# A change to a kernel

A Trainium2 kernel in raw Bass. Each change is traced through the code before it is run; then its result is given, and at the end why.

## The inputs

From the reference program:

~~~python
D_MODEL = 1024
BATCH = 1
SEQ = 512
DEPTH = 1
DEC_BATCH = 8
DEC_SEQ = 4
PAST_LEN = 4096
PAGE_SIZE = 128
HEAD_DIM = 64
NSA_HEADS = 8
NSA_KV_GROUPS = 2
NSA_REP = NSA_HEADS // NSA_KV_GROUPS
NSA_N_BRANCH = 3
CMP_BLOCK = 32
CMP_STRIDE = 16
CMP_SPAN = CMP_BLOCK // CMP_STRIDE
CMP_HIDDEN = 128
SEL_BLOCK = 64
N_SEL = 16
NSA_WINDOW = 512
BLOCKS_PER_PAGE = PAGE_SIZE // SEL_BLOCK
DIL_CONFIGS = ((128, 1), (512, 4), (2048, 16))
N_DIL_GROUPS = 3
DIL_HEADS = 8
SGU_CHUNK = 128
SGU_GROUPS = 8
SGU_WIDTH = SGU_GROUPS * HEAD_DIM
D_FF = 4 * D_MODEL
N_BRANCHES = 3
NSA_Q_W = NSA_HEADS * HEAD_DIM
NSA_KV_W = NSA_KV_GROUPS * HEAD_DIM
DIL_W = DIL_HEADS * HEAD_DIM
COL_SPLITS = (NSA_Q_W, 2 * NSA_N_BRANCH * NSA_KV_W, NSA_N_BRANCH * NSA_HEADS, 3 * N_DIL_GROUPS * DIL_W, 2 * SGU_WIDTH, N_BRANCHES * D_MODEL)
D_IN = sum(COL_SPLITS)
SPLIT_POINTS = tuple(int(c) for c in np.cumsum(COL_SPLITS)[:-1])
BLOCK_Q = 128
SEL_Q_BLOCK = 32
FORCED_SCORE = 1e4
RMS_EPS = 1e-6
~~~

The reference program's inputs, by name, type and shape:

~~~text
x_prompt: float32 [1, 512, 1024]
x_sample: float32 [8, 4, 1024]
cache_cmp_kv: float32 [320, 1, 128, 2, 2, 64]
cache_sel_kv: float32 [320, 1, 128, 2, 2, 64]
cache_win_kv: float32 [8, 1, 512, 2, 2, 64]
cache_dil1_kv: float32 [8, 1, 128, 2, 8, 64]
cache_dil2_kv: float32 [8, 1, 512, 2, 8, 64]
cache_dil3_kv: float32 [8, 1, 2048, 2, 8, 64]
page_table: int32 [8, 32]
norm_mix_g: float32 [1, 1024]
w_in: float32 [1, 1024, 10008]
cmp_pe: float32 [1, 2, 32, 64]
cmp_w1: float32 [1, 2, 2048, 128]
cmp_b1: float32 [1, 2, 128]
cmp_w2: float32 [1, 2, 128, 64]
sgu_ln_g: float32 [1, 512]
sgu_ln_b: float32 [1, 512]
sgu_w: float32 [1, 8, 128, 128]
sgu_b: float32 [1, 8, 128]
w_branch_a: float32 [1, 512, 1024]
w_branch_b: float32 [1, 512, 1024]
w_branch_c: float32 [1, 512, 1024]
w_out: float32 [1, 1024, 1024]
norm_mlp_g: float32 [1, 1024]
w_up: float32 [1, 1024, 4096]
w_down: float32 [1, 4096, 1024]
norm_final_g: float32 [1024]
~~~

## The kernel

This version passes the check below. Parts that the changes do not touch are left out, as marked.

~~~python
from contextlib import ExitStack
import numpy as np
import concourse.bass as bass
from concourse import mybir
F32 = mybir.dt.float32
I32 = mybir.dt.int32
ALU = mybir.AluOpType
ACT = mybir.ActivationFunctionType
AX = mybir.AxisListType
P = 128
D = 1024
KD = D // P
SEQ = 512
B = 8
S = 4
NS = B * S
NT = SEQ + NS
HT = NT // 2
NI = SEQ // P
# ... lines 20 to 22 left out
DH = 64
G = 2
R = 4
SCALE = DH ** -0.5
# ... lines 27 to 30 left out
HID = 128
# ... lines 32 to 37 left out
GELU_C = 0.7978845608028654
GELU_A = 0.044715
RMS_EPS = 1e-6
LN_EPS = 1e-5
RING = 6
UNIT = KD * P
DILK = 128 + 512 + 512
WINS = (128, 512, 2048)
C_ID = 0
C_ONE = C_ID + P
C_EPS = C_ONE + P
# ... lines 49 to 56 left out
C_END = C_TRI + P
# ... lines 58 to 73 left out
    for at, d in ((C_MC, 1), (C_M4, 4), (C_M16, 16)):
# ... lines 75 to 85 left out
    at = np.arange(P)
# ... lines 87 to 111 left out
U_V = 0
# ... lines 113 to 133 left out
    at = 1304 + 4608
# ... lines 135 to 142 left out
    at = 1304 + 4608 + 1024
# ... lines 144 to 180 left out
class Chain:
    def __init__(self, eng, sem):
        self.eng, self.sem, self.n, self.base, self.per = eng, sem, 0, 0, 0
# ... lines 184 to 186 left out
    def link(self, ins):
        self.n += 1
        ins.then_inc(self.sem, 1)
        self.wait()
    def count(self, ins):
        self.n += 1
        ins.then_inc(self.sem, 1)
    def wait(self):
        at = self.base + self.n
        hold(self.eng, self.sem, at)
# ... lines 197 to 208 left out
def trunk(nc, t):
    ctx = ExitStack()
    with ctx:
        def sb(name, shape, stack=ctx, dt=F32):
            return stack.enter_context(nc.sbuf_tensor(name, shape, dt))
        def sem(name):
            return ctx.enter_context(nc.semaphore(name))
        banks = [ctx.enter_context(nc.psum_tensor(f"bank{i}", [P, 512], F32)) for i in range(8)]
        con = sb("con", [P, C_END])
        row = sb("row", [P, R_END])
        norm_g = sb("norm_g", [P, 3, KD])
        hT = sb("hT", [P, KD, NT])
        oaT = sb("oaT", [P, R, NT])
        obT = sb("obT", [P, 4, NT])
        ocT = sb("ocT", [P, 4, NT])
# ... lines 224 to 226 left out
        bgate = sb("bgate", [P, 2, 3])
        ident = con[:, C_ID:C_ID + P]
        ones = con[:, C_ONE:C_ONE + P]
        names = ("const_landed g_landed sq_ready ss_ready std_ready h_ready w_used "
                 "dve_chain act_chain bulk_done out_done store_done".split())
        sm = {n: sem(n) for n in names}
        x_landed = [sem(f"input_landed{k}") for k in range(KD)]
        w_landed = [sem(f"w_landed{i}") for i in range(RING)]
        MET[0] = sm["const_landed"]
        dve_chain = Chain(None, sm["dve_chain"])
        def ring_slot(wr, u):
            return wr[:, u % RING, :]
# ... lines 239 to 243 left out
        def bulk_copies(eng, n):
            for name, b in bulk[sent["n"]:sent["n"] + n]:
                src, dst = t["cache_" + name], t["new_" + name]
# ... lines 247 to 258 left out
        def load_units(sp, wr, u0, n):
            for u in range(u0, u0 + n):
                if u >= RING:
                    sp.wait_ge(sm["w_used"], u - RING + 1)
                sp.dma_start(ring_slot(wr, u), t["w"][u]).then_inc(w_landed[u % RING], 16)
        def unit_landed(eng, u, turn=0, per=0):
            hold(eng, w_landed[u % RING], turn * (per // RING * 16) + 16 * (u // RING + 1))
# ... lines 266 to 275 left out
        bias = sb("bias", [HID, 2], pc)
        xk = sb("xk", [P, KD * NT], pc)
        xT = xk[:, :].rearrange("p (k q) -> p k q", k=KD)
# ... lines 279 to 282 left out
        p1 = ExitStack()
        p12 = ExitStack()
        wr = sb("wring", [P, RING, UNIT], pR)
        PBUF = 3
# ... lines 287 to 290 left out
        att_d = sb("att_d", [P, PBUF, 3], pR)
        qaT = sb("qaT", [P, R, SEQ], p12)
# ... lines 293 to 298 stand in the diff
        gate_t = sb("gate_t", [24, NT], p1)
        uT = att[:, 0:4 * NT].rearrange("p (n q) -> p n q", n=4)
        vn = att[:, 4 * NT:4 * NT + (NI + 1) * 512].rearrange("p (i c) -> p i c", i=NI + 1)
        tmp = att[:, 5 * NT + 2560 - NT:5 * NT + 2560]
        tmp2 = att[:, 5 * NT + 2560:6 * NT + 2560]
        mean = sb("mean", [P, 1], p1)
        var = sb("var", [P, NI + 1], p1)
# ... lines 306 to 314 stand in the diff
        s_tr_read = sem("tr_read")
        s_gexp = sem("gate_tanh")
# ... lines 317 to 323 stand in the diff
        s_ln = sem("ln_centred")
        s_lnv = sem("ln_squares_summed")
        s_std = sem("ln_deviation")
# ... lines 327 to 360 stand in the diff
            for k in range(KD):
                pe.matmul(banks[n % 2][0:m, 0:HT], w[:, k * P:k * P + m], hT[:, k, 0:HT],
                          start=(k == 0), stop=(k == KD - 1))
            for k in range(KD):
# ... lines 365 to 370 stand in the diff
                sp.dma_start(con[:, 0:C_HEAD], t["con"][:, 0:C_HEAD]).then_inc(sm["const_landed"], 16)
# ... lines 372 to 378 stand in the diff
                             ).then_inc(s_sgl, 16)
                sp.dma_start(ln_gb[:, 1, :], t["ln_b"].to_broadcast([P, 512])
# ... lines 381 to 388 stand in the diff
                sp.dma_start(w2[:, :, :], t["w2"]).then_inc(s_cw, 16)
                sp.dma_start(pe_t[:, :, :], t["pe_t"]).then_inc(s_cw, 16)
                sp.dma_start(b1[:, :], t["b1"]).then_inc(s_cw, 16)
                sp.wait_ge(s_t_read, 14)
# ... lines 393 to 416 stand in the diff
                bulk_copies(pool, 5)
            @block.scalar
            def _(act):
                ch = Chain(act, sm["act_chain"])
                for k in range(KD):
# ... lines 422 to 445 stand in the diff
                        act.wait_ge(s_uo, n)
                    else:
                        act.wait_ge(s_lnv, NI + 1)
                    bP, bS = banks[n % 2], banks[2 + n % 2]
                    act.activation(uT[:, n, 0:HT], bP[:, 0:HT], ACT.Copy)
                    act.activation(uT[:, n, HT:NT], bS[:, 0:HT], ACT.Copy)
                    act.activation(tmp[:, 0:HT], bP[:, 0:HT], ACT.Square)
                    act.activation(tmp[:, HT:NT], bS[:, 0:HT], ACT.Square).then_inc(s_t_read, 1)
                    act.wait_ge(s_gel2, 6 + n)
                    act.activation(tmp2[:, :], tmp2[:, :], ACT.Tanh, scale=GELU_C).then_inc(s_gel3, 1)
                act.activation(var[:, :], var[:, :], ACT.Sqrt, scale=1.0 / 512,
                               bias=con[:, C_EPS + 1:C_EPS + 2]).then_inc(s_std, 1)
                for n in range(10):
                    act.wait_ge(sm["w_used"], n + 9)
                    dst = qaT[:, n, :] if n < 4 else kvT[:, n - 4, :]
                    act.activation(dst[:, 0:HT], banks[n % 2][:, 0:HT], ACT.Copy).then_inc(s_t_read, 1)
                act.wait_ge(sm["w_used"], 19)
                act.activation(gate_t[:, 0:HT], banks[0][0:24, 0:HT], ACT.Tanh, scale=0.5)
                act.activation(gate_t[:, HT:NT], banks[2][0:24, 0:HT], ACT.Tanh,
                               scale=0.5).then_inc(s_t_read, 1)
            @block.vector
# ... lines 467 to 477 stand in the diff
                    dve.tensor_tensor(tmp2[0:m, 0:w], tmp2[0:m, 0:w], x, ALU.mult).then_inc(s_gel2, 1)
# ... lines 479 to 488 stand in the diff
                    ch.link(dve.tensor_scalar(v, v, 0.5, None, ALU.mult))
                    ch.link(dve.tensor_reduce(mean[0:m, 0:1], v, AX.X, ALU.add))
                    ch.link(dve.tensor_scalar(mean[0:m, 0:1], mean[0:m, 0:1], 1.0 / 512, None,
                                              ALU.mult))
                    dve.tensor_scalar(v, v, mean[0:m, 0:1], None, ALU.subtract).then_inc(s_ln, 1)
                for n in range(4):
                    dve.wait_ge(s_t_read, 1 + n)
                    inner(uT[:, n, :], P, NT)
                    dve.wait_ge(s_gel3, NI + 2 + n)
                    outer(uT[:, n, :], P, NT).then_inc(s_uo, 1)
                def a_tile(n):
                    dve.wait_ge(sm["w_used"], n + 9)
                    dst = qaT[:, n, :] if n < 4 else kvT[:, n - 4, :]
                    dstS = qaS[:, n, :] if n < 4 else kvS[:, n - 4, :]
                    dve.tensor_copy(dst[:, HT:SEQ], banks[2 + n % 2][:, 0:SEQ - HT])
                    dve.tensor_copy(dstS, banks[2 + n % 2][:, SEQ - HT:HT]).then_inc(s_t_readS, 1)
                a_tile(0)
                dve.wait_ge(s_sgl, 16 * 9)
                dve.wait_ge(s_std, 1)
                ch.link(dve.reciprocal(var[:, :], var[:, :]))
                for i in range(NI + 1):
# ... lines 510 to 514 left out
                    dve.tensor_tensor(v, v, ln_gb[0:m, 1, :], ALU.add).then_inc(s_v_ready, 1)
                    if i == 2:
                        a_tile(1)
                ch.count(dve.tensor_scalar(pt[:, :], pt[:, :], 0, LAST_PAGE, ALU.max, ALU.min))
                for h in range(8):
                    dve.tensor_tensor(wsT[:, h, :], wsT[:, h, :], con[:, C_TRI:C_TRI + P], ALU.mult)
                    last = dve.tensor_tensor(ws4[:, h, :], ws4[:, h, :], row[0:NS, R_SGU:R_SGU + NS],
# ... lines 522 to 526 left out
                for j in range(2):
                    dve.tensor_copy(v_nat[:, j, :, :].rearrange("p i d -> p (i d)"),
                                    banks[6 + j][:, :]).then_inc(s_tr_read, 1)
# ... lines 530 to 568 stand in the diff
                    if n >= 6:
                        pe.wait_ge(s_t_readS, n - 5)
                    last = t_tile(pe, wr, U_U + n, n, m=24 if n == 14 else P)
                    last.then_inc(sm["w_used"], 1)
                pe.wait_ge(s_t_read, 14)
                pe.wait_ge(s_t_readS, 10)
                for j, kv in enumerate((3, 5)):
                    for i in range(NI):
                        last = pe.transpose(banks[6 + j][:, i * P:i * P + P],
                                            kvT[:, kv, i * P:i * P + P], ident)
                last.then_inc(s_tr_ready, 1)
# ... lines 580 to 608 stand in the diff
        s_bias = sem("cmp_bias_summed")
        s_bias2 = sem("cmp_bias_ready")
        s_cx = sem("cmp_rows_ready")
# ... lines 612 to 643 left out
        def hidden_act(act, nseg, hidT, sqT, kv, n0):
            hold(act, s_hid, n0 + kv + 1)
            act.activation(hidT[:, kv, :, 0:nseg],
                           banks[0][:, 0:G * nseg].rearrange("p (g s) -> p g s", g=G),
                           ACT.Identity, bias=bias[:, kv:kv + 1]).then_inc(s_c1, 1)
            hold(act, s_c2, n0 + kv + 1)
            act.activation(sqT[:, kv, :, 0:nseg - 1], hidT[:, kv, :, 0:nseg - 1],
                           ACT.Square).then_inc(s_c3, 1)
        def tanh_act(act, nseg, inT, kv, n0):
            hold(act, s_c4, n0 + kv + 1)
            act.activation(inT[:, kv, :, 0:nseg - 1], inT[:, kv, :, 0:nseg - 1], ACT.Tanh,
                           scale=GELU_C).then_inc(s_c5, 1)
        def join_dve(dve, nseg, hidT, kv, n0):
            hold(dve, s_c1, n0 + kv + 1)
            h = hidT[:, kv, :, 0:nseg - 1]
            dve.tensor_tensor(h, h, banks[1][:, 0:G * nseg].rearrange(
                "p (g s) -> p g s", g=G)[:, :, 1:nseg], ALU.add).then_inc(s_c2, 1)
# ... lines 661 to 772 left out
        def tanh_unit_act(act, b, kv):
            act.wait_ge(s_hi, 2 * b + kv + 1)
            act.activation(hsq[:, :, 0:NC_S], hsq[:, :, 0:NC_S], ACT.Tanh,
                           scale=GELU_C * GELU_A).then_inc(s_ht, 1)
# ... lines 777 to 794 left out
        def project_act(act, b):
# ... lines 796 to 798 left out
            act.activation(vc[0:P - 1, b, 1, :], banks[7][0:P - 1, 256 + P:512], ACT.Copy,
                           scale=0.5).then_inc(s_h2r, 1)
# ... lines 801 to 828 left out
        def flip_short_pe(pe, n):
            r, hh, r0, i, w = place(n)
            pe.wait_ge(s_ptc, 3 * n + 1)
            pe.transpose(banks[2][0:NC_P, 0:P], att_T[n % PBUF][:, 2 * w:2 * w + NC_P],
                         ident).then_inc(s_tp, 1)
# ... lines 834 to 847 left out
        def exps_act(act, n):
# ... lines 849 to 851 left out
            for k, (o, ww) in enumerate(((2 * w, NC_P), (0, w), (w, w))):
                last = act.activation(T[:, o:o + ww], T[:, o:o + ww], ACT.Exp, scale=SCALE,
                                      bias=att_m[:, n % PBUF, k:k + 1],
                                      accum_out=att_d[:, n % PBUF, k:k + 1])
            last.then_inc(s_exp, 1)
        def copies_long_act(act, n):
# ... lines 858 to 860 left out
            for k in range(2):
                act.wait_ge(s_tp, 3 * n + k + 1)
                act.activation(att_pT[n % 2][:, 512 * k:512 * k + w], banks[2 + k][:, 0:w],
                               ACT.Copy).then_inc(s_ptc, 1)
        def copy_short_act(act, n):
            act.wait_ge(s_tp, 3 * n + 3)
            act.activation(att_pT[n % 2][0:NC_P, 1024:1024 + P], banks[2][0:NC_P, 0:P],
                           ACT.Copy).then_inc(s_ptc, 1)
# ... lines 869 to 885 left out
        def norm_dve(dve, ch, n):
# ... lines 887 to 896 left out
            ch.count(dve.tensor_scalar(c, c, d[:, 0:1], None, ALU.mult))
            ch.count(dve.tensor_scalar(T[:, 0:w], T[:, 0:w], d[:, 1:2], None, ALU.mult))
            dve.tensor_scalar(T[:, w:2 * w], T[:, w:2 * w], d[:, 2:3], None,
                              ALU.mult).then_inc(s_prob, 1)
        def turn_out(act, r):
            act.wait_ge(s_pv, NBLK * r + NBLK)
            act.activation(oaT[:, r, 0:SEQ], banks[4][:, :], ACT.Copy).then_inc(s_att, 1)
        with nc.Block() as block:
            @block.sync
            def _(sp):
                for c in range(CHUNKS):
# ... lines 908 to 913 stand in the diff
                hidden_act(act, nsegp, hidp, sqp, 0, 0)
                chunk_act(act, 0)
# ... lines 916 to 920 left out
                act.activation(kcP[:, :], banks[0][:, 0:NC_P], ACT.Copy, scale=0.5)
                act.activation(vcP[:, :], banks[1][0:NC_P, 0:P], ACT.Copy, scale=0.5).then_inc(s_ckr, 1)
# ... lines 923 to 942 left out
            def _(dve):
                ch = dve_chain.on(dve)
                for kv in range(2):
                    for g in range(G):
                        for j2 in range(2):
                            src = kvT[g * DH:g * DH + DH, kv, :].rearrange(
# ... lines 949 to 954 left out
                dve.sem_inc(s_bias2, 1)
# ... lines 956 to 979 left out
            def _(pe):
# ... lines 981 to 1079 left out
        def half_act(act, products):
            for n in products:
# ... lines 1082 to 1097 left out
                act.activation(gst3[:, g % 2, HT * hf:HT * hf + HT], banks[6 + hf][:, 0:HT], ACT.Tanh,
                               scale=0.5).then_inc(s_ev[hf], 1)
# ... lines 1100 to 1198 left out
        def mask3_dve(dve, ch, b, groups):
            t, i, w, wc, first, nt = step_of(b)
            for g in groups:
# ... lines 1202 to 1204 left out
                for hh in range(2):
# ... lines 1206 to 1209 left out
                    ins = dve.tensor_tensor(head(b, hh)[:, at:at + n], banks[bank + hh][:, 0:n], m,
# ... lines 1211 to 1269 left out
            def _(pool):
                bulk_copies(pool, len(bulk) - sent["n"])
            @block.scalar
            def _(act):
                fill = Fill()
                for b in range(-4, STEPS):
                    fill.step(b)
                    half_act(act, fill.take(4))
                    if b >= 0:
                        if b % 4 == 0:
                            for k in range(5):
                                turn_act(act, b, k)
                                half_act(act, fill.take(1))
                        for k in range(flip_groups(b)):
                            flip3_act(act, b, k)
                            half_act(act, fill.take(2))
                        half_act(act, fill.take(2))
                        if b + 1 < STEPS:
                            exp3_act(act, b + 1)
                        values3_act(act, b)
                    elif b == -1:
                        half_act(act, fill.take(14))
                        exp3_act(act, 0)
                    half_act(act, fill.take())
# ... lines 1294 to 1323 left out
            def _(pe):
                fill = Fill()
                for b in range(-4, STEPS):
                    fill.step(b)
                    more = -1 <= b < STEPS - 1
                    if more:
                        scores_ab_pe(pe, b + 1)
                    half_pe(pe, fill.take(4))
                    if b >= 0:
                        if b % 4 == 0:
                            for k in range(5):
                                turn_pe(pe, b, k)
                                half_pe(pe, fill.take(1))
                        for k in range(flip_groups(b)):
                            flip3_pe(pe, b, k)
                            half_pe(pe, fill.take(2))
                            if k == 0 and more:
                                scores_c_pe(pe, b + 1)
                        half_pe(pe, fill.take(2))
                        values3_pe(pe, b)
                    elif b == -1:
                        scores_c_pe(pe, 0)
                        half_pe(pe, fill.take(14))
                    half_pe(pe, fill.take())
# ... lines 1348 to 1813 left out
            def _(sp):
                def load_new(gg):
                    for g in range(3):
                        w = WINS[g]
                        sp.dma_start(dvn[S * g:S * g + S, :, :],
                                     t[f"new_dil{g + 1}"][GB * gg:GB * gg + GB, w - S:w, 512:1024]
                                     .rearrange("b s n -> s b n")).then_inc(s_dn, 16)
                for n in range(NQ):
                    load_quad(sp, mybir.EngineType.SP, 0, n)
                for k in range(2):
                    sp.dma_start(vnew[S * k:S * k + S, :, :], t["scr_v"][:, k, :].rearrange(
                        "(b s) n -> s b n", s=S)).then_inc(s_vn, 16)
                load_new(0)
                for n in range(NQ, len(QUADS)):
                    load_quad(sp, mybir.EngineType.SP, 0, n)
                    if n == SECOND + NQ + 1:
                        sp.wait_ge(s_dvv, 10)
                        load_new(1)
            @block.gpsimd
            def _(pool):
                for n in range(len(QUADS)):
                    load_quad(pool, mybir.EngineType.Pool, 1, n)
# ... lines 1836 to 1954 left out
        th = sb("th", [P, 3, 4 * HT], p6)
# ... lines 1956 to 2025 left out
        def residual_dve(dve, x, p, p1, scale, s_done, base, made, kept, s_last):
            u2, u3 = u7[:, 0, :], u7[:, 1, :]
            def add(out, a):
                if scale == 1.0:
                    ins = dve.tensor_tensor(out, a, out, ALU.add)
                else:
                    ins = dve.scalar_tensor_tensor(out=out, in0=a, scalar=scale, in1=out,
# ... lines 2033 to 2092 left out
        with nc.Block() as block:
            @block.sync
            def _(sp):
                def load_gates(f):
                    for h in range(2):
                        sp.dma_start(gm[:, f % GM, h, :], t["scr_gates"][2 * f + h]
                                     ).then_inc(s_gl[f % GM], 16)
                for x in range(3):
                    load_stream(sp, x)
                for f in range(2):
                    load_gates(f)
                for x in range(3, 6):
                    load_stream(sp, x)
                for f in range(2, GM):
                    load_gates(f)
                for x in range(6, 26):
                    sp.wait_ge(s_bu, x - 5 if x < 18 else 12 + (x - 18) // 2 + 1)
                    load_stream(sp, x)
                    if x < 14:
                        sp.wait_ge(s_br, 4 * (x - 5) + 1)
                        load_gates(x - 2)
                    if x < 14 and x >= 6 + 0:
                        sp.dma_start(x6[:, x - 6, :], t["xT"][:, x - 6, :]).then_inc(s_x6, 16)
            @block.scalar
            def _(act):
                for f in range(4):
                    act.wait_ge(s_bm, 6 * f + 1)
                    if f:
                        act.wait_ge(s_bs, 11 * (f - 1) + 3)
                    act.activation(u7[:, 4, :], prod_bank(f, 1), ACT.Copy).then_inc(s_bk, 1)
                    if f < 3:
                        act.wait_ge(s_bs, 11 * f + 11)
                        squares_act(act, f, 0)
            @block.vector
            def _(dve):
# ... lines 2128 to 2137 left out
                for f in range(12):
                    jp, i = f // 3, f % 3
                    dve.wait_ge(s_gl[f % GM], 16 + 32 * (f // GM + 1))
                    for q, (h, b) in enumerate(((0, 0), (1, 0), (0, 1), (1, 1))):
# ... lines 2142 to 2148 left out
                        if i:
                            dve.wait_ge(s_br, 4 * f + q + 1)
                            ins = dve.tensor_tensor(m, m, g, ALU.add)
# ... lines 2152 to 2221 left out
        rstd = th[:, 0, 0:NT]
# ... lines 2223 to 2273 left out
        with nc.Block() as block:
            @block.sync
            def _(sp):
                for v in range(3, 32):
                    sp.wait_ge(s_u7, v - 2)
                    for x in range(U7 + 2 * v, U7 + 2 * v + 2):
                        load_stream(sp, x)
                for hf in range(2):
                    for m in range(2 if hf == 0 else 4):
                        n = 4 if hf == 0 else 2
                        sp.wait_ge(sm["h_ready"], 3 * KD + KD * hf + n * m + n)
                        sp.dma_start(t["yT"][:, n * m:n * m + n, HT * hf:HT * hf + HT],
                                     hT[:, n * m:n * m + n, HT * hf:HT * hf + HT]
                                     ).then_inc(sm["out_done"], 16)
            @block.scalar
            def _(act):
                def root(n, hf, bank):
                    act.wait_ge(sm["ss_ready"], 2 * n + hf)
                    act.activation(rstd[:, HT * hf:HT * hf + HT], bank[:, 0:HT], ACT.Sqrt,
                                   scale=1.0 / D, bias=con[:, C_EPS:C_EPS + 1]
                                   ).then_inc(sm["std_ready"], 1)
                for hf in range(2):
                    root(1, hf, banks[4 + hf])
                for n, at in enumerate(FIRST):
                    act.wait_ge(s_pr, n + 1) if n < 3 else act.wait_ge(s_u7, 1)
                    act.activation(u7[:, at, :], first_bank(at), ACT.Relu).then_inc(s_ar, 1)
                for i in range(1, 16):
                    act.wait_ge(s_pr, up_made(i, 1))
                    if i > 1:
                        act.wait_ge(s_rd, up_read(i - 1, 2))
                    act.activation(u7[:, 4, :], prod_bank7(i, 1), ACT.Copy).then_inc(s_ar, 1)
                for jp in range(4):
                    act.wait_ge(s_dp, DP + 6 * jp + 1)
                    if jp == 0:
                        act.wait_ge(s_rd, up_read(15, 2))
                    act.activation(u7[:, 4, :], prod_bank7(16 + jp, 1), ACT.Copy).then_inc(s_ar, 1)
                    act.wait_ge(s_dr, DR + 11 * jp + 11)
                    if jp < 3:
                        squares_act(act, jp, 1)
                for hf in range(2):
                    root(2, hf, banks[hf])
            @block.vector
            def _(dve):
# ... lines 2317 to 2371 left out
                for i in range(1, 16):
                    g, k = i // 4, i % 4
                    p = {n: prod_bank7(i, n) for n in ORDER}
                    u2, u3, c1, c2, p1 = (u7[:, n, :] for n in range(5))
# ... lines 2376 to 2429 left out
            def _(pe):
                pair_landed(pe, 0)
                for hf in range(2):
                    for k in range(KD):
                        pe.wait_ge(sm["h_ready"], KD + KD * hf + k + 1)
# ... lines 2435 to 2494 left out
        with nc.Block() as block:
            @block.sync
            def _(sp):
                sp.wait_ge(sm["out_done"], 48 + 16 * 6)
                sp.wait_ge(sm["store_done"], 256)
                sp.wait_ge(sm["bulk_done"], 16 * sent["n"])
_OUTS = [("yT", (P, KD, NT)), ("kvT", (P, 6, SEQ)), ("kvS", (P, 6, NS)), ("dilT", (4, P, 6, SEQ)),
         ("new_win", (B, 512, 256)), ("new_dil1", (B, 128, 1024)), ("new_dil2", (B, 512, 1024)),
         ("new_dil3", (B, 2048, 1024)), ("sgu_v", (NS, 512))]
# ... lines 2504 to 2510 stand in the diff
       ("dil_k12", (B, 4, 2, P, 512)), ("dil_v", (B, P, 9, 512)),
       ("cache_win", (B, 512, 256)), ("cache_dil1", (B, 128, 1024)), ("cache_dil2", (B, 512, 1024)),
       ("cache_dil3", (B, 2048, 1024))]
DEBUG = []
def kernel(x_prompt, x_sample, cache_cmp_kv, cache_sel_kv, cache_win_kv, cache_dil1_kv,
# ... lines 2516 to 2521 left out
    x = np.concatenate([f(x_prompt)[0], f(x_sample).reshape(NS, D)], 0)
    con, row = shape_constants()
    a = {
        "xT": x.reshape(NT, KD, P).transpose(2, 1, 0),
        "con": con, "row": row,
        "norm_g": np.stack([f(norm_mix_g)[0], f(norm_mlp_g)[0], f(norm_final_g)]
# ... lines 2528 to 2530 left out
        "ln_g": f(sgu_ln_g), "ln_b": f(sgu_ln_b),
        "wsT": f(sgu_w)[0].transpose(2, 0, 1),
# ... lines 2533 to 2539 stand in the diff
        "b1": f(cmp_b1)[0].T,
        **sample_caches(f(cache_cmp_kv)[:, 0], f(cache_sel_kv)[:, 0], f(cache_win_kv)[:, 0],
# ... lines 2542 to 2579 left out
~~~

## The check

Each version is built for the chip and then run in the instruction-level simulator with its race detector on. The run must end, and the outputs must be finite and agree with the reference within bounds. A version can fail by a data race, a semaphore race, a deadlock, NaN or inf, wrong values, a read of memory that it has not written, or a refusal by the build. The simulator fills memory that was never written with NaN and refuses most reads of bytes that still belong to an earlier tile.

## Change 1, to the kernel above

~~~diff
--- before.py
+++ after.py
@@ -293,6 +293,8 @@
         kvT = sb("kvT", [P, 6, SEQ], p12)
         v_nat = sb("v_nat", [P, 2, NI, P], p12)
         gate_n = sb("gate_n", [P, NI, 24], p12)
+        newn = sb("newn", [NS, 4, P], p12)
+        gate_s = sb("gate_s", [NS, 24], p12)
         def sq(k):
             return oaT[:, k, :] if k < 4 else obT[:, k - 4, :]
         rstd = sb("rstd", [P, NT], p1)
@@ -306,9 +308,8 @@
         ln_gb = sb("ln_gb", [P, 2, 512], p1)
         wsT = sb("wsT", [P, 8, P], p1)
         ws4 = sb("ws4", [NS, 8, NS], p1)
-        bs = sb("bs", [2, 4, P + NS], p1)
-        half = sb("half", [2, P], p1)
-        newn = sb("newn", [NS, 4, P], p1)
+        bs = sb("bs", [P, 4, P + NS], p1)
+        rcol = sb("rcol", [P, NI + 1], p1)
         s_t_read = sem("t_read")
         s_t_readS = sem("t_readS")
         s_tr_ready = sem("tr_ready")
@@ -317,7 +318,10 @@
         s_gate = sem("gate_ready")
         s_uo = sem("u_ready")
         s_vz = sem("v_bank_ready")
-        s_vz_read = sem("v_bank_read")
+        s_vz_read = sem("v_rows_scaled")
+        s_gel0 = sem("v_rows_squared")
+        s_xg = sem("input_weighted")
+        s_rr = sem("deviations_turned")
         s_gel1 = sem("gelu_square")
         s_gel2 = sem("gelu_inner")
         s_gel3 = sem("gelu_tanh")
@@ -327,34 +331,28 @@
         s_v_ready = sem("v_ready")
         s_ws = sem("spatial_weights_ready")
         s_mix = sem("mixed_ready")
-        s_mix_read = sem("mixed_read")
         s_rows = sem("gate_rows_landed")
         s_scr = sem("scratch_written")
         s_sgl = sem("sgu_landed")
         s_cw = sem("cmp_weights_landed")
         s_stat = sem("rows_written")
-        def rms_act(act, ch, src, sqb, n, rstd, squares=True):
-            for k in range(KD if squares else 0):
-                act.activation(sqb(k), src[:, k, :], ACT.Square).then_inc(sm["sq_ready"], 1)
-            act.wait_ge(sm["ss_ready"], n + 1)
+        def squares_pe(pe, k):
+            pe.wait_ge(sm["sq_ready"], k + 1)
             for hf in range(2):
-                last = act.activation(rstd[:, HT * hf:HT * hf + HT], banks[hf][:, 0:HT], ACT.Sqrt,
-                                      scale=1.0 / D, bias=con[:, C_EPS:C_EPS + 1])
-            last.then_inc(sm["std_ready"], 1)
-        def rms_pe(pe, sqb, n):
-            for k in range(KD):
-                pe.wait_ge(sm["sq_ready"], KD * n + k + 1)
-                for hf in range(2):
-                    last = pe.matmul(banks[hf][:, 0:HT], ones, sqb(k)[:, HT * hf:HT * hf + HT],
-                                     start=(k == 0), stop=(k == KD - 1))
-            last.then_inc(sm["ss_ready"], 1)
-        def rms_dve(dve, ch, src, dst, n, rstd):
-            dve.wait_ge(sm["std_ready"], n + 1)
-            ch.link(dve.reciprocal(rstd[:, :], rstd[:, :]))
-            for k in range(KD):
-                dve.scalar_tensor_tensor(out=dst[:, k, :], in0=src[:, k, :],
-                                         scalar=norm_g[:, n, k:k + 1], in1=rstd[:, :],
-                                         op0=ALU.mult, op1=ALU.mult).then_inc(sm["h_ready"], 1)
+                last = pe.matmul(banks[hf][:, 0:HT], ones, sq(k)[:, HT * hf:HT * hf + HT],
+                                 start=(k == 0), stop=(k == KD - 1))
+            if k == KD - 1:
+                last.then_inc(sm["ss_ready"], 1)
+        ROWS = (NI,) + tuple(range(NI))
+        def rows_of(i):
+            return P if i < NI else NS
+        def v_bank(i):
+            return banks[4 + i] if i < NI else banks[3]
+        def v_product(pe, i, k):
+            m = rows_of(i)
+            return pe.matmul(v_bank(i)[0:m, :], xT[:, k, i * P:i * P + m],
+                             ring_slot(wr, U_V + k // 2)[:, (k % 2) * 512:(k % 2) * 512 + 512],
+                             start=(k == 0), stop=(k == KD - 1))
         def t_tile(pe, wr, u, n, turn=0, per=0, m=P):
             unit_landed(pe, u, turn, per)
             w = ring_slot(wr, u)
@@ -365,6 +363,8 @@
                 last = pe.matmul(banks[2 + n % 2][0:m, 0:HT], w[:, k * P:k * P + m],
                                  hT[:, k, HT:NT], start=(k == 0), stop=(k == KD - 1))
             return last
+        def mix_bank(n):
+            return banks[(1, 4, 5, 0)[n]]
         with nc.Block() as block:
             @block.sync
             def _(sp):
@@ -372,7 +372,9 @@
                 sp.dma_start(norm_g[:, :, :], t["norm_g"]).then_inc(sm["const_landed"], 16)
                 for k in range(KD):
                     sp.dma_start(xT[:, k, :], t["xT"][:, k, :]).then_inc(x_landed[k], 16)
-                load_units(sp, wr, 0, RING)
+                    if k in (0, 3):
+                        load_units(sp, wr, k // 3, 1)
+                load_units(sp, wr, 2, RING - 2)
                 sp.dma_start(con[:, C_HEAD:], t["con"][:, C_HEAD:]).then_inc(s_sgl, 16)
                 sp.dma_start(row[:, :], t["row"]).then_inc(s_sgl, 16)
                 sp.dma_start(ln_gb[:, 0, :], t["ln_g"].to_broadcast([P, 512])
@@ -381,8 +383,9 @@
                              ).then_inc(s_sgl, 16)
                 sp.dma_start(wsT[:, :, :], t["wsT"]).then_inc(s_sgl, 16)
                 sp.dma_start(ws4[:, :, :], t["ws4"]).then_inc(s_sgl, 16)
-                sp.dma_start(bs[:, :, :], t["bs"]).then_inc(s_sgl, 16)
-                sp.dma_start(half[:, :], t["half"]).then_inc(s_sgl, 16)
+                for hh in range(2):
+                    sp.dma_start(bs[hh * DH:hh * DH + DH, :, :],
+                                 t["bs"][hh:hh + 1].to_broadcast([DH, 4, P + NS])).then_inc(s_sgl, 16)
                 sp.dma_start(pt[:, :], t["page_table"]).then_inc(s_sgl, 16)
                 load_units(sp, wr, RING, U_DIL - RING)
                 sp.dma_start(w1[:, :, :, :], t["w1"]).then_inc(s_cw, 16)
@@ -393,24 +396,17 @@
                 sp.wait_ge(s_t_readS, 10)
                 sp.dma_start(t["kvT"], kvT[:, :, :]).then_inc(sm["out_done"], 16)
                 sp.dma_start(t["kvS"], kvS[:, :, :]).then_inc(sm["out_done"], 16)
-                sp.wait_ge(s_gate, 1)
-                for i in range(24):
-                    g, r, c = i // 12, i // 3 % 4, i % 3
-                    sp.dma_start(t["scr_gate"][:, g, :, r:r + 1, c].rearrange("b s o -> o b s"),
-                                 gate_t[i:i + 1, SEQ:NT].rearrange("o (b s) -> o b s", s=S),
-                                 allow_slow_non_contiguous=True).then_inc(s_scr, 16)
-                sp.wait_ge(s_tr_read, 3)
+                sp.wait_ge(s_v_ready, NI + 1)
+                sp.dma_start(t["sgu_v"], vn[0:NS, NI, :]).then_inc(sm["out_done"], 16)
+                sp.wait_ge(s_tr_read, 4)
+                for g in range(G):
+                    sp.dma_start(t["scr_gate"][:, g].rearrange("b s r c -> b s (r c)"),
+                                 gate_s[:, 12 * g:12 * g + 12]).then_inc(s_scr, 16)
                 sp.dma_start(t["scr_v"], newn[:, 0:2, :]).then_inc(s_scr, 16)
                 for i in range(2):
                     for b in range(B):
                         sp.dma_start(t["new_win"][b, 512 - S:512, P * i:P * i + P],
                                      newn[S * b:S * b + S, 2 + i, :]).then_inc(sm["store_done"], 16)
-                sp.wait_ge(s_scr, 16 * 25)
-                sp.dma_start(bgate[:, :, :], t["scr_gate"].rearrange(
-                    "(t j) g s r c -> (j g s r) t c", t=2)).then_inc(s_rows, 16)
-                sp.wait_ge(s_v_ready, NI + 1)
-                sp.dma_start(t["sgu_v"], vn[0:NS, NI, :]).then_inc(sm["out_done"], 16)
-                sp.wait_ge(s_rows, 16)
             @block.gpsimd
             def _(pool):
                 pool.wait_ge(s_sgl, 16 * 9)
@@ -422,24 +418,23 @@
                     act.wait_ge(x_landed[k], 16)
                     act.activation(sq(k), xT[:, k, :], ACT.Square).then_inc(sm["sq_ready"], 1)
                 act.wait_ge(sm["const_landed"], 32)
-                rms_act(act, ch, xT, sq, 0, rstd, squares=False)
-                for i in range(NI + 1):
-                    m = P if i < NI else NS
-                    if i < NI:
-                        act.wait_ge(s_vz, i + 1)
-                    else:
-                        act.wait_ge(sm["w_used"], 4)
+                act.wait_ge(sm["ss_ready"], 1)
+                for hf in range(2):
+                    last = act.activation(rstd[:, HT * hf:HT * hf + HT], banks[hf][:, 0:HT], ACT.Sqrt,
+                                          scale=1.0 / D, bias=con[:, C_EPS:C_EPS + 1])
+                last.then_inc(sm["std_ready"], 1)
+                for i, at in enumerate(ROWS):
+                    m = rows_of(at)
+                    act.wait_ge(s_vz_read, i + 1)
                     if i:
                         act.wait_ge(s_lnv, i)
-                    act.activation(vn[0:m, i, :], banks[4 + i % 2][0:m, :], ACT.Copy)
-                    act.activation(tmp[0:m, 0:512], banks[4 + i % 2][0:m, :],
-                                   ACT.Square).then_inc(s_vz_read, 1)
+                    act.activation(tmp[0:m, 0:512], vn[0:m, at, :], ACT.Square).then_inc(s_gel0, 1)
                     act.wait_ge(s_gel2, i + 1)
                     act.activation(tmp2[0:m, 0:512], tmp2[0:m, 0:512], ACT.Tanh,
                                    scale=GELU_C).then_inc(s_gel3, 1)
                     act.wait_ge(s_ln, i + 1)
-                    act.activation(tmp[0:m, 0:512], vn[0:m, i, :], ACT.Square,
-                                   accum_out=var[0:m, i:i + 1]).then_inc(s_lnv, 1)
+                    act.activation(tmp[0:m, 0:512], vn[0:m, at, :], ACT.Square,
+                                   accum_out=var[0:m, at:at + 1]).then_inc(s_lnv, 1)
                 for n in range(4):
                     act.wait_ge(sm["w_used"], 5 + n)
                     if n:
@@ -467,11 +462,24 @@
             def _(dve):
                 ch = dve_chain.on(dve)
                 dve.wait_ge(sm["const_landed"], 32)
+                ch.count(dve.memset(var[:, :], 1.0))
                 for k in range(KD):
-                    dve.wait_ge(x_landed[k], 16)
-                last = dve.memset(var[:, :], 1.0)
-                ch.count(last)
-                rms_dve(dve, ch, xT, hT, 0, rstd)
+                    dve.wait_ge(sm["sq_ready"], k + 1)
+                    dve.tensor_scalar(xT[:, k, :], xT[:, k, :], norm_g[:, 0, k:k + 1], None,
+                                      ALU.mult).then_inc(s_xg, 1)
+                dve.wait_ge(sm["std_ready"], 1)
+                dve.reciprocal(rstd[:, :], rstd[:, :]).then_inc(s_stat, 1)
+                dve.wait_ge(s_stat, 1)
+                dve.wait_ge(s_xg, KD)
+                def normed(k):
+                    dve.tensor_tensor(hT[:, k, :], xT[:, k, :], rstd[:, :], ALU.mult).then_inc(
+                        sm["h_ready"], 1)
+                for k in range(4):
+                    normed(k)
+                dve.wait_ge(s_rr, 1)
+                turned = banks[2][:, 0:32 * NI + 32].rearrange("p (i c) -> p i c", c=32)
+                ch.count(dve.tensor_copy(rcol[:, 0:NI], turned[:, 0:NI, 0]))
+                ch.link(dve.tensor_copy(rcol[0:NS, NI:NI + 1], turned[0:NS, NI, 0:1]))
                 def inner(x, m, w):
                     ch.link(dve.tensor_scalar(tmp2[0:m, 0:w], tmp[0:m, 0:w], GELU_A, 1.0, ALU.mult,
                                               ALU.add))
@@ -479,10 +487,17 @@
                 def outer(x, m, w):
                     return dve.scalar_tensor_tensor(out=x, in0=tmp2[0:m, 0:w], scalar=1.0, in1=x,
                                                     op0=ALU.add, op1=ALU.mult)
-                for i in range(NI + 1):
-                    m = P if i < NI else NS
-                    v = vn[0:m, i, :]
+                for i, at in enumerate(ROWS):
+                    m = rows_of(at)
+                    v = vn[0:m, at, :]
+                    dve.wait_ge(s_vz, i + 1)
+                    dve.tensor_scalar(v, v_bank(at)[0:m, :], rcol[0:m, at:at + 1], None,
+                                      ALU.mult).then_inc(s_vz_read, 1)
+                    if i == 0:
+                        for k in range(4, KD):
+                            normed(k)
                     dve.wait_ge(s_vz_read, i + 1)
+                    dve.wait_ge(s_gel0, i + 1)
                     inner(v, m, 512)
                     dve.wait_ge(s_gel3, 1 + i)
                     ch.link(outer(v, m, 512))
@@ -530,39 +545,65 @@
                 dve.wait_ge(s_t_read, 15)
                 dve.tensor_scalar(gate_t[:, :], gate_t[:, :], 0.5, 0.5, ALU.mult,
                                   ALU.add).then_inc(s_gate, 1)
+                def mixed(n):
+                    x = (tmp, tmp2)[n % 2][:, 0:512]
+                    dve.wait_ge(s_mix, n + 1)
+                    ch.link(dve.tensor_tensor(
+                        x.rearrange("p (c q) -> p c q", c=NI),
+                        mix_bank(n)[:, :].rearrange("p (c q) -> p c q", c=NI),
+                        bs[:, n, 0:P].unsqueeze(1).to_broadcast([P, NI, P]), ALU.add))
+                    ch.count(dve.scalar_tensor_tensor(out=ocT[:, n, 0:SEQ], in0=x, scalar=0.5,
+                                                      in1=uT[:, n, 0:SEQ], op0=ALU.mult, op1=ALU.mult))
+                for n in range(3):
+                    mixed(n)
                 dve.wait_ge(s_tr_ready, 2)
                 dve.tensor_copy(newn[:, :, :].rearrange("p i d -> p (i d)"),
                                 banks[6][0:NS, :]).then_inc(s_tr_read, 1)
-                dve.tensor_copy(gate_n[:, :, :], banks[7][:, 0:NI * 24].rearrange(
-                    "p (i c) -> p i c", i=NI)).then_inc(s_tr_read, 1)
-                for n in range(4):
-                    dve.wait_ge(s_mix, n + 1)
-                    dve.scalar_tensor_tensor(out=ocT[:, n, 0:SEQ], in0=banks[(n + 1) % 2][:, :],
-                                             scalar=0.5, in1=uT[:, n, 0:SEQ], op0=ALU.mult,
-                                             op1=ALU.mult)
-                    dve.scalar_tensor_tensor(out=ocT[:, n, SEQ:NT], in0=banks[2 + (n + 1) % 2][:, 0:NS],
-                                             scalar=0.5, in1=uT[:, n, SEQ:NT], op0=ALU.mult,
-                                             op1=ALU.mult).then_inc(s_mix_read, 1)
+                ch.count(dve.tensor_copy(gate_n[:, :, :], banks[7][:, 0:NI * 24].rearrange(
+                    "p (i c) -> p i c", i=NI)))
+                dve.tensor_copy(gate_s[:, :], banks[7][0:NS, NI * 24:NI * 24 + 24]
+                                ).then_inc(s_tr_read, 1)
+                mixed(3)
+                ch.wait()
+                x = tmp[:, 0:4 * NS].rearrange("p (n q) -> p n q", n=4)
+                ch.link(dve.tensor_tensor(x, banks[3][:, 0:4 * NS].rearrange("p (n q) -> p n q", n=4),
+                                          bs[:, :, P:P + NS], ALU.add))
+                ch.link(dve.scalar_tensor_tensor(out=ocT[:, :, SEQ:NT], in0=x, scalar=0.5,
+                                                 in1=uT[:, :, SEQ:NT], op0=ALU.mult, op1=ALU.mult))
             @block.tensor
             def _(pe):
                 pe.wait_ge(sm["const_landed"], 32)
-                rms_pe(pe, sq, 0)
+                for k in range(4):
+                    if k % 2 == 0:
+                        unit_landed(pe, U_V + k // 2)
+                    pe.wait_ge(s_xg, k + 1)
+                    for i in ROWS:
+                        last = v_product(pe, i, k)
+                    if k % 2:
+                        last.then_inc(sm["w_used"], 1)
+                    if k < 2:
+                        for j in range(4 * k, 4 * k + 4):
+                            squares_pe(pe, j)
+                pe.wait_ge(s_xg, KD)
+                for i in ROWS:
+                    for k in range(4, KD):
+                        if i == ROWS[0] and k % 2 == 0:
+                            unit_landed(pe, U_V + k // 2)
+                        last = v_product(pe, i, k)
+                        if i == ROWS[-1] and k == 5:
+                            last.then_inc(sm["w_used"], 1)
+                    last.then_inc(s_vz, 1)
+                    if i == ROWS[0]:
+                        pe.wait_ge(s_stat, 1)
+                        for j in range(NI + 1):
+                            m = rows_of(j)
+                            last = pe.transpose(banks[2][0:m, 32 * j:32 * j + 32],
+                                                rstd[0:32, j * P:j * P + m], ident[0:32, 0:32])
+                        last.then_inc(s_rr, 1)
+                pe.wait_ge(s_vz, NI + 1)
+                pe.sem_inc(sm["w_used"], 1)
                 pe.wait_ge(sm["h_ready"], KD)
-                for i in range(NI + 1):
-                    m = P if i < NI else NS
-                    if i >= 2:
-                        pe.wait_ge(s_vz_read, i - 1)
-                    for k in range(KD):
-                        if i == 0 and k % 2 == 0:
-                            unit_landed(pe, U_V + k // 2)
-                        w = ring_slot(wr, U_V + k // 2)
-                        last = pe.matmul(banks[4 + i % 2][0:m, :], hT[:, k, i * P:i * P + m],
-                                         w[:, (k % 2) * 512:(k % 2) * 512 + 512],
-                                         start=(k == 0), stop=(k == KD - 1))
-                        if i == NI and k % 2:
-                            last.then_inc(sm["w_used"], 1)
-                    if i < NI:
-                        last.then_inc(s_vz, 1)
+                pe.wait_ge(s_vz_read, 1)
                 for n in range(15):
                     if n >= 2:
                         pe.wait_ge(s_t_read, n - 1)
@@ -580,29 +621,26 @@
                 pe.wait_ge(s_ws, 1)
                 pe.wait_ge(s_v_ready, NI + 1)
                 for n in range(4):
-                    if n >= 2:
-                        pe.wait_ge(s_mix_read, n - 1)
-                    elif n == 1:
+                    if n == 3:
                         pe.wait_ge(s_t_read, 15)
                         pe.wait_ge(s_tr_read, 2)
                         for j, kv in enumerate((3, 5, 4, 5)):
                             pe.transpose(banks[6][0:NS, j * P:j * P + P], kvS[:, kv, :], ident)
                         pe.wait_ge(s_gate, 1)
-                        for i in range(NI):
-                            last = pe.transpose(banks[7][:, i * 24:i * 24 + 24],
-                                                gate_t[:, i * P:i * P + P], ident[0:24, 0:24])
+                        for i in range(NI + 1):
+                            m = rows_of(i)
+                            last = pe.transpose(banks[7][0:m, i * 24:i * 24 + 24],
+                                                gate_t[:, i * P:i * P + m], ident[0:24, 0:24])
                         last.then_inc(s_tr_ready, 1)
-                    bP, bS = banks[(n + 1) % 2], banks[2 + (n + 1) % 2]
                     for c in range(NI + 1):
-                        m = P if c < NI else NS
-                        dst = bP[:, c * P:c * P + P] if c < NI else bS[:, 0:NS]
-                        bb = bs[:, n, 0:P] if c < NI else bs[:, n, P:P + NS]
-                        pe.matmul(dst, half[:, :], bb, start=True, stop=False)
+                        m = rows_of(c)
                         for hh in range(2):
                             h = 2 * n + hh
+                            r = slice(hh * DH, hh * DH + DH)
+                            dst = mix_bank(n)[r, c * P:c * P + P] if c < NI \
+                                else banks[3][r, n * NS:n * NS + NS]
                             w = wsT[:, h, :] if c < NI else ws4[:, h, :]
-                            last = pe.matmul(dst[hh * DH:hh * DH + DH, :],
-                                             vn[0:m, c, h * DH:h * DH + DH], w, start=False,
+                            last = pe.matmul(dst, vn[0:m, c, h * DH:h * DH + DH], w, start=True,
                                              stop=True)
                     last.then_inc(s_mix, 1)
         p1.close()
@@ -908,6 +946,12 @@
                     load_chunk(sp, c)
                 sp.wait_ge(s_x, CHUNKS)
                 load_units(sp, wr, U_DIL, RING)
+            @block.gpsimd
+            def _(pool):
+                pool.wait_ge(s_scr, 48)
+                pool.dma_start(bgate[:, :, :], t["scr_gate"].rearrange(
+                    "(t j) g s r c -> (j g s r) t c", t=2)).then_inc(s_rows, 16)
+                pool.wait_ge(s_rows, 16)
             @block.scalar
             def _(act):
                 act.sem_inc(s_att, 1)
@@ -2504,7 +2548,7 @@
 _SCRATCH = [("scr_gates", (24, P, NT)), ("scr_gate", (B, G, S, R, 3)), ("scr_v", (NS, 2, P))]
 _IN = [("xT", (P, KD, NT)), ("con", (P, C_END)), ("row", (P, R_END)), ("norm_g", (P, 3, KD)),
        ("w", (N_UNITS, P, UNIT)), ("ln_g", (1, 512)), ("ln_b", (1, 512)), ("wsT", (P, 8, P)),
-       ("ws4", (NS, 8, NS)), ("bs", (2, 4, P + NS)), ("half", (2, P)),
+       ("ws4", (NS, 8, NS)), ("bs", (2, 4, P + NS)),
        ("w1", (P, 2, 16, HID)), ("w2", (HID, 2, DH)), ("pe_t", (P, 2, 16)), ("b1", (HID, 2)),
        ("page_table", (1, B * PAGES)), ("cmp_pages", (320, P, 256)), ("sel_pages", (320, P, 256)),
        ("win_k", (B, P, 512)), ("win_v", (B, P, 4, P)), ("dil_k0", (B, P, 512)),
@@ -2533,7 +2577,6 @@
         "ws4": np.tile(f(sgu_w)[0, :, :S, :S].transpose(2, 0, 1), (B, 1, B)),
         "bs": np.concatenate([f(sgu_b)[0], np.tile(f(sgu_b)[0, :, :S], (1, B))], 1
                              ).reshape(4, 2, P + NS).transpose(1, 0, 2),
-        "half": np.repeat(np.eye(2, dtype=np.float32), DH, 1),
         "w1": f(cmp_w1)[0].reshape(2, 16, P, HID).transpose(2, 0, 1, 3),
         "w2": f(cmp_w2)[0].transpose(1, 0, 2),
         "pe_t": f(cmp_pe)[0].reshape(2, 16, P).transpose(2, 0, 1),
~~~

### Trace

1. The diff in order.
- Space: `newn` moves to p12, `gate_s` [32,24] is new there, `bs` becomes [P,4,160], `rcol` is new, `half` goes.
- Semaphores: `s_gel0`, `s_xg`, `s_rr` are new, `s_vz_read` is renamed, `s_mix_read` goes.
- The rms helpers become `squares_pe`, `v_product`, `ROWS`, `v_bank`, `mix_bank`.
- SP: weight units 0 and 1 are interleaved with x, `bs` is loaded twice, gates are stored from `gate_s`, and the `bgate` load leaves.
- ACT, DVE, PE: V is formed from gain-weighted `xT`, scaled later by `rcol`. Mixing uses banks 1, 4, 5, 0 and bank 3.
- Phase 2 gets a gpsimd part. `half` leaves the inputs.

2. Space. `bs` costs 4·160·4 = 2560 B per partition whatever its partition count. `half` frees 512 B and `rcol` adds 20 B. p12 gains 2048 + 96 B after p1 closes. The total cannot be formed.

3. SP counts. `s_sgl` gets con, row, ln_g, ln_b, wsT, ws4, bs twice and pt, which is 9, matching `16 * 9`. Units: k=0 gives `load_units(..,0,1)`, k=3 gives unit 1, then 2 to 5. Every unit is loaded once. `t["bs"][hh:hh+1]` broadcasts to [64,4,160] and fills rows 64·hh upward, as `half` did by matmul.

4. Can DVE overwrite `xT` before ACT has squared it? `dve.wait_ge(sm["sq_ready"], k + 1)` stands before each in-place multiply, and ACT had waited for `x_landed[k]`. PE squares read `sq(k)`, another buffer. The later residual input is reloaded: `sp.dma_start(x6[...], t["xT"]...)`.

5. PE start. k=0: unit 0, `s_xg`≥1, five products into banks 3,4,5,6,7 with start, then squares 0 to 3 into banks 0,1. k=1: products, `w_used`=1, squares 4 to 7, `ss_ready`=1. k=3: `w_used`=2. Squares and V groups lie in separate banks, so no start flag clears another open group. For the last row k=5 gives `w_used`=3, and `pe.sem_inc` after `s_vz`≥5 gives 4. Later `5 + n` waits keep their meaning.

6. Is there a cycle through `s_stat`? PE waits for it after row NI's products. DVE's reciprocal needs `std_ready`, ACT needs `ss_ready`, already issued by PE; DVE's `s_xg` loop needs only ACT. Then `s_rr` frees DVE, whose next wait `s_vz`≥1 is already due. No cycle. Other uses of `s_stat` could lie in omitted lines; nothing printed shows one.

7. `rcol`. The transposes put `rstd[0:32, ...]` into bank 2 at columns 32j, the last with 32 rows. All rows of `rstd` hold the same sum, because `ones` made it, so column 0 is the token's factor. Bank 2 columns 0:160 are viewed as 5×32; DVE reads rows 0:32 for j=4. `ch.count` then `ch.link` covers both copies and the earlier `memset(var)`. The Trainium skill's VectorE page warns that a same-engine pointer scalar can be read stale without a semaphore. The link supplies that wait before `rcol[0:m, at:at + 1]` is used.

8. V loop, i=0, at=4: DVE scales bank 3 into `vn[0:32,4]`, `s_vz_read`=1; normed 4 to 7 follow; ACT squares into `tmp`, `s_gel0`=1; DVE waits for both. i=2, at=1: ACT waits `s_vz_read`≥3 and `s_lnv`≥2, and the latter follows DVE's last read of `tmp` through `s_ln`. i=4, at=3: bank 7, `var` column 3. The U tiles still need `s_gel2` 6+n, five V increments before them.

9. Do the T tiles overwrite unread banks? Tile 0 takes banks 0 and 2. ACT's roots and DVE's `rcol` copies both precede `h_ready`=8. Tile 1 takes banks 1 and 3; `pe.wait_ge(s_vz_read, 1)` is exactly the bank 3 read. Banks 6,7 are rewritten after `s_t_read`≥14, which follows ACT's wait for `s_vz_read`≥5.

10. Mixing. n=0 writes banks 1 and 3: tile 13 was their last user, released by `s_t_read`≥14 and `s_t_readS`≥10. Banks 4 and 5 were read before `s_v_ready`≥5. n=3 takes bank 0 after `s_t_read`≥15. Each product is one start matmul on 64 rows and its own columns. The PSUM page of the Trainium skill says start clears bits, not data, so the earlier columns of bank 3 stay. DVE touches bank 3 only after `s_mix`=4, so no collision there.

11. Order of DVE and PE at the end. DVE runs mixed 0,1,2 needing `s_mix`=3; PE reaches n=3 needing `s_gate`, already incremented before mixed(0), and `s_tr_read`≥2 from `v_nat`. Then `s_tr_ready`=2 releases DVE. mixed(2) reuses `tmp`: mixed(1)'s link awaited mixed(0)'s count. The sample part reuses `tmp` after mixed(3)'s link covered mixed(2), and `ch.wait()` covers the rest. The algebra 0.5·(mix+bs)·u is unchanged.

12. Stores. `s_tr_read` gets 2+1+1=4, matching `sp.wait_ge(s_tr_read, 4)`; `gate_n` precedes `gate_s`. Removed SP waits: `s_gate` 1, `s_scr` 400 and `s_rows`. The sources `newn` and `gate_s` live in p12 and outlast p1. Scratch DMAs are now three, and `pool.wait_ge(s_scr, 48)` is the full sum, so partial completions of several DMAs cannot satisfy it early. Pool waits for `s_rows` before its block ends. `sgu_v` reads `vn`, and neither version prints a wait for it before phase 2; its place behind `s_v_ready` is the same, and phase 2's writes to `att` are partly omitted.

13. Is the gate store legal? The destination is [8,4,12] with steps 96,12,1; the source is [32,12]. Elements match, 384 each, in the same order, and the partition is dim 0 only on SBUF, as the DMA rules want. b and s cannot merge (96 ≠ 4·12). Whether the builder demands equal shapes is not stated by the Trainium skill. This is an open point, not a finding.

14. Weighing. No printed line gives a race, a cycle or a wrong number. The riskiest new access is the reuse of bank 3 by tile 1 after V's sample rows, closed by `pe.wait_ge(s_vz_read, 1)` with `ROWS` starting at NI. The remaining doubts are the unequal shapes of the gate store and the unseen space total. The forecast is that it passes.

Verdict before the run: it passes the check (chance of passing: 72 in 100).

### Result

The version passed the check. It also gave the right result on a Trainium2 chip.

## Why change 1 passed

A near version failed with a data race:

~~~text
RaceCondition: Single-core race (core 0)
READ(th) without proper synchronization with prior op WRITE(th) which is Activation instruction #693, but this READ is only synchronized with Activation instructions through #692.
Prior Instruction I-16123 : ACT Activation wait:S[ss_ready]>=2 out=[dt.float32@th_set:[[3264, 128], [1, 272]]] in=[dt.float32@bank4_set:[[512, 128], [1, 272]], dt.float32@con_set+256:[[2434, 128], [1, 1]], 0.0009765625, 0] func=ActivationFunctionType.Sqrt  update:S[std_ready]++1
Current Instruction I-16212 : DVE Reciprocal wait:S[std_ready]>=2 out=[dt.float32@th_set:[[3264, 128], [1, 272]]] in=[dt.float32@th_set:[[3264, 128], [1, 272]]]  update:S[dve_chain]++1
~~~

From that version to this one:

~~~diff
--- before.py
+++ after.py
@@ -469,6 +469,6 @@
                                       ALU.mult).then_inc(s_xg, 1)
                 dve.wait_ge(sm["std_ready"], 1)
-                ch.link(dve.reciprocal(rstd[:, :], rstd[:, :]))
-                dve.sem_inc(sm["std_ready"], 1)
+                dve.reciprocal(rstd[:, :], rstd[:, :]).then_inc(s_stat, 1)
+                dve.wait_ge(s_stat, 1)
                 dve.wait_ge(s_xg, KD)
                 def normed(k):
@@ -595,5 +595,5 @@
                     last.then_inc(s_vz, 1)
                     if i == ROWS[0]:
-                        pe.wait_ge(sm["std_ready"], 2)
+                        pe.wait_ge(s_stat, 1)
                         for j in range(NI + 1):
                             m = rows_of(j)
~~~

The easiest place to break was the signal that DVE's reciprocal of `rstd` is done, which PE needs before turning `rstd`. This version uses `.then_inc(s_stat, 1)` and `pe.wait_ge(s_stat, 1)`, so in the printed lines only ACT raises `std_ready`. Its count is 1 after phase 1, 2 after `root(1, 0, ...)` and 3 after `root(1, 1, ...)`.

The near version added `dve.sem_inc(sm["std_ready"], 1)`, so the count was already 2 before the late root. The message shows the result: I-16123, a Sqrt from bank4 waiting for `ss_ready` >= 2, is `root(1, 0, ...)`. I-16212, the DVE Reciprocal of the same 272 columns of `th`, waits only for `std_ready` >= 2. The stray increment satisfies that wait, and DVE is ordered through Activation #692, not #693.

The rule, from the message and the printed counts: a semaphore whose total is waited on in a later block should come to the same total there, unless the later waits are changed with it. The early reuse was harmless where it stood; the fault appeared far away.

The other risks close in the code: `pe.wait_ge(s_vz_read, 1)` guards bank 3, the link guards `rcol`, and `pool.wait_ge(s_scr, 48)` equals all three scratch stores.

The trace in hindsight. The forecast was right. Steps 6 to 11 decided it: they follow the reciprocal, the turned deviations, the banks and the mixing order to the lines that close them. Step 6 traced `s_stat` for a cycle, but never checked that the later total of `std_ready` stays unchanged, which is the risk the near version shows. The pass settles step 13's open point on the gate store's unequal shapes and step 2's unformed space total: the build took both. Step 6's doubt on other uses of `s_stat` and step 12's on the `sgu_v` source rest on left-out lines; this run reported no fault there, and the chip run gave the right result.

To carry over. When a change adds a handshake inside one block of a kernel with cumulative semaphores, check every later wait on the semaphore it increments, since one extra increment can satisfy a wait in a much later block early.
